# A change to a kernel

A Trainium2 kernel in raw Bass. Each change is traced through the code before it is run; then its result is given, and at the end why.

## The inputs

From the reference program:

~~~python
D_MODEL = 1024
BATCH = 1
SEQ = 256
DEPTH = 1
CHUNK = 64
Q_BLOCK = 128
SB_HEADS = 8
SB_HEAD_DIM = 64
DA_HEADS = 4
DA_HEAD_DIM = 64
SB_WIDTH = SB_HEADS * SB_HEAD_DIM
DA_WIDTH = DA_HEADS * 2 * DA_HEAD_DIM
IN_WIDTH = 3 * SB_WIDTH + 3 * DA_WIDTH
N_BRANCH = 2
ROPE_THETA = 500000.0
ROPE_DIM = DA_HEAD_DIM // 4
D_FF = ((8 * D_MODEL // 3 + 255) // 256) * 256
EPS = 1e-6
NEG_INF = -1e30
DEPTH_2 = 2
N_A = DEPTH_2 // 2
N_B = DEPTH_2 - N_A
RMS_EPS = 1e-6
FOX_HEADS = 16
FOX_HEAD_DIM = D_MODEL // FOX_HEADS
FOX_WIDTH = FOX_HEADS * FOX_HEAD_DIM
MLA_HEADS = 16
MLA_NOPE = 64
MLA_ROPE = 32
MLA_V = 64
KV_RANK = 4 * MLA_V
Q_RANK = 12 * MLA_V
ROPE_THETA_2 = 10000.0
D_FF_2 = ((8 * D_MODEL // 3 + 255) // 256) * 256
_drawn_inputs = setup_inputs
def setup_inputs(seed=0):
    out = dict(first_inputs(seed))
    for name, value in second_inputs(seed + 1).items():
        if name != "x":
            out[name + "_2"] = value
    return out
def setup_inputs(seed=0):
    import zlib
    import numpy as np
    out = dict(_drawn_inputs(seed))
    spreads = {}
    factors = {'g_q': 4.433,
     'g_k': 5.702,
     'lam_q1': 8.0,
     'lam_k2': 2.751,
     'g_sub': 4.644,
     'b_gate': 8.0,
     'g_ffn': 3.568,
     'attn_norm_2': 6.24,
     'ffn_norm_2': 3.477,
     'kv_norm_2': 8.0,
     'ckv_norm_2': 8.0,
     'cq_norm_2': 8.0,
     'final_norm_2': 2.785}
    for name, (base, spread) in spreads.items():
        noise = np.random.default_rng([zlib.crc32(name.encode()), seed]).standard_normal(out[name].shape)
        drawn = base * np.exp(spread * noise) if base else spread * noise
        out[name] = __import__('jax').numpy.asarray(drawn.astype(out[name].dtype))
    for name, factor in factors.items():
        out[name] = (out[name] * factor).astype(out[name].dtype)
    return out
~~~

## The kernel

This version passes the check below. Parts that the changes do not touch are left out, as marked.

~~~python
from contextlib import ExitStack
import numpy as np
import concourse.bass as bass
from concourse import mybir
P = 128
TOK = 256
D = 1024
NC = D // P
DFF = ((8 * D // 3 + 255) // 256) * 256
NG = DFF // 256
SLAB = 1024
SLOTS = 6
# ... lines 13 to 17 left out
HEADS = 16
# ... lines 19 to 22 left out
FOX = FFN1 + 6 * NG
FOXO = FOX + 24
# ... lines 25 to 46 left out
C_ID = 0
# ... lines 48 to 52 left out
C_TRIF = 768
C_MCHUNK = 1024
C_MCAUSAL = 1408
C_COS = 1792
C_SIN = 2048
C_COLS = 2304
# ... lines 59 to 65 stand in the diff
MLA_LAST = 14
def trunk(nc, xT_d, slab_d, vec_d, con_d, pos_d, out_d):
    f32, f32r, i32 = mybir.dt.float32, mybir.dt.float32r, mybir.dt.int32
    ALU, ACT = mybir.AluOpType, mybir.ActivationFunctionType
    with ExitStack() as ctx:
        def sb(name, shape, dt=f32):
            return ctx.enter_context(nc.sbuf_tensor(name, shape, dt))
        def sem(name):
            return ctx.enter_context(nc.semaphore(name))
        stage = sb("stage", [P, SLOTS, SLAB])
        w_hi = sb("w_hi", [P, SLOTS, SLAB], f32r)
        w_lo = sb("w_lo", [P, SLOTS, SLAB], f32r)
        xT = sb("xT", [P, NC, TOK])
        a_pair = sb("a_pair", [P, NC, 2 * TOK], f32r)
        a_hi, a_lo = a_pair[:, :, 0:TOK], a_pair[:, :, TOK:2 * TOK]
# ... lines 81 to 83 left out
        con = sb("con", [P, C_END])
# ... lines 85 to 87 left out
        r_col = sb("r_col", [P, 2])
# ... lines 89 to 91 left out
        forget = sb("forget", [P, 96])
# ... lines 93 to 98 left out
        tmp = sb("tmp", [P, 6, TOK])
        small = sb("small", [P, 64])
        bank = [ctx.enter_context(nc.psum_tensor(f"bank{i}", [P, 512], f32)) for i in range(8)]
# ... lines 102 to 111 left out
        fox_v = span(arena, 4096, 2048).rearrange("p (t n) -> p t n", t=2)
# ... lines 113 to 131 left out
        wf_split = sb("wf_split", [P, NC, 32], f32r)
        wf_hi, wf_lo = wf_split[:, :, 0:16], wf_split[:, :, 16:32]
        ident = span(con, C_ID, P)
# ... lines 135 to 146 left out
        hi_made, lo_made, slab_done = sem("hi_made"), sem("lo_made"), sem("slab_done")
        x_ready, ahi_ready, alo_ready = sem("x_ready"), sem("ahi_ready"), sem("alo_ready")
        bhi_ready, blo_ready = sem("bhi_ready"), sem("blo_ready")
        sum_done, r_ready, col_ready = sem("sum_done"), sem("r_ready"), sem("col_ready")
        qk_taken, v_taken = sem("qk_taken"), sem("v_taken")
# ... lines 152 to 169 left out
        wf_ready, wfhi_ready, f_done, f_abs, f_log, f_ready, c_done, pick_ready, chi_ready, decay_ready = (
            sem(n) for n in ("wf_ready", "wfhi_ready", "f_done", "f_abs", "f_log", "f_ready", "c_done", "pick_ready",
                             "chi_ready", "decay_ready"))
        s_done, s_taken, p_exp, p_ready, t_done, t_taken, o_done, o_hi, o_lo = (
            sem(n) for n in ("s_done", "s_taken", "p_exp", "p_ready", "t_done", "t_taken", "o_done", "o_hi", "o_lo"))
# ... lines 175 to 186 left out
        pick_clear, f_raw, f_turned = sem("pick_clear"), sem("f_raw"), sem("f_turned")
# ... lines 188 to 197 left out
        def gain(m, c):
            return span(vec, V_GAIN + 8 * m + c, 1)
        def half(b, i):
            return bank[b][:, i * TOK:(i + 1) * TOK]
        def acc(n):
# ... lines 203 to 211 stand in the diff
            k = (g - HEADS) // 2
            if g % 2:
                return bank[3 if 2 * k < MLA_ROWS else 4]
            return bank[6]
        GATE_BANK = (4, 2)
# ... lines 217 to 223 left out
        def pair_bank(side, j):
            return bank[(1, 0)[side] if j else 3]
        def da_swapped(side):
            return tmp[:, 2 * side:2 * side + 2, :]
# ... lines 228 to 241 left out
        def uq_bank(step):
            if step[0] == "R":
                return half(4 if int(step[1]) else 3, 0)
            pair = 2 * int(step[1]) + (step[0] == "B")
# ... lines 246 to 254 left out
        def _(sp):
# ... lines 256 to 264 left out
            sp.dma_start(con[:, :], con_d).then_inc(in_con, 16)
# ... lines 266 to 268 left out
            def load(n, at):
                m = n - SLOTS
                sp.wait_ge(lo_made, (uq_slab("B" + UQ_STEP[m][1]) if m in UQ_STEP else m) + 1)
                if n == GAP:
                    sp.dma_start(stage[:, n % SLOTS, 0:8], slab_d[at, :, 0:8]).then_inc(loaded[n % SLOTS], 16)
                else:
                    sp.dma_start(stage[:, n % SLOTS, :], slab_d[at]).then_inc(loaded[n % SLOTS], 16)
# ... lines 276 to 283 left out
            def ffn_loads(base, first=0):
                for n in range(base, base + 5):
                    load(n, n - first)
                with sp.Fori(0, NG - 1) as i:
                    for c, shift in enumerate((1, 1, -2, 0, 0, 0)):
                        n = base + 5 + c
                        sp.wait_ge(lo_made, i * SLOTS + (n + 1 - SLOTS))
                        sp.dma_start(stage[:, n % SLOTS, :],
                                     slab_d[bass.ds(i * SLOTS + (n + shift - first), 1)].rearrange("a p n -> p (a n)")
                                     ).then_inc(loaded[n % SLOTS], 16)
                load(base + 6 * NG - 1, base + 6 * NG - 1 - first)
            def swap_halves(side, j):
                if side:
                    sp.wait_ge(k_normed, j + 1)
                else:
                    sp.wait_ge(qk_taken, 16 if j else 12)
# ... lines 300 to 304 left out
                for head in (0, 64):
                    for to, at in ((head, head + 8), (head + 8, head)):
                        sp.dma_start(da_swapped(side)[to:to + 8, :, :], x[at:at + 8, :, :]).then_inc(rot_done[side], 16)
            for n in range(SLOTS, FFN1):
                load(n, n)
                if n == SLOTS + 2:
                    sp.wait_ge(g_clear, 1)
                    for head in (0, 64):
                        for to, at in ((head, head + 8), (head + 8, head)):
                            sp.dma_start(g_swapped[to:to + 8, :], vec_d[at:at + 8, V_GQ:V_GQ + 2]).then_inc(g_in, 16)
                if n - GATE in (3, 6, 9, 11):
# ... lines 316 to 322 stand in the diff
            for n in range(FFN2 + 6 * NG, FFN3):
                if n - UQ == 8:
                    rotary_rows(1, (0, 1))
                load(n, n + (0 if n < G0 else 4 if n < UK else -3 if n < GAP else -1))
                if n - UQ == 8:
# ... lines 328 to 331 left out
            for i, (c, count) in enumerate(OUT_PARTS[:-1]):
# ... lines 333 to 336 left out
        def _(pe):
            def mm(out, lhsT, rhs, start):
                return nc.tensor.matmul(out, lhsT, rhs, start=start, stop=True, skip_group_check=True)
            def by_weights(slot, col, out, x_hi, x_lo, start):
                hi, lo = w_hi[:, slot, col:col + P], w_lo[:, slot, col:col + P]
# ... lines 342 to 344 left out
            def by_tokens(hi, lo, out, x_hi, x_lo, start):
                mm(out, x_hi, hi, start)
                mm(out, x_lo, hi, False)
                return mm(out, x_hi, lo, False)
            def first_column_slabs(n, outs, m):
                pe.wait_ge(lo_made, n + len(outs))
                def product(i, k, low):
                    slot, w = (n + i) % SLOTS, slice(k * P, k * P + P)
                    if low:
                        return mm(outs[i], w_hi[:, slot, w], a_lo[:, k, :], False)
# ... lines 355 to 365 left out
                for ins in last:
                    ins.then_inc(slab_done, 1)
            def very_first_slabs():
                for i, ks in ((0, range(0, 4)), (0, range(4, 6)), (1, range(0, 4)), (0, range(6, 8)), (1, range(4, 8))):
                    for k in ks:
                        if k == 0:
                            pe.wait_ge(half_lo[i], 1)
                        if k == 4:
                            pe.wait_ge(lo_made, i + 1)
                        pe.wait_ge(alo_ready, k + 1)
                        last = by_weights(i, k * P, half(QK_BANK[i], 0), a_hi[:, k, :], a_lo[:, k, :], k == 0)
                    if ks[-1] == 7:
                        last.then_inc(slab_done, 1)
            def column_slab(n, slot, out, hi=a_hi, lo=a_lo, kv=False):
                pe.wait_ge(lo_made, n + 1)
# ... lines 381 to 384 left out
                last.then_inc(slab_done, 1)
            def row_slab(n, slot, x_hi, x_lo, first, free={}, order=range(NC), between=None):
                pe.wait_ge(lo_made, n + 1)
                for c in order:
                    if c in free:
                        pe.wait_ge(*free[c])
                    if between and c == 2:
                        between()
                    last = by_weights(slot, c * P, acc(c), x_hi, x_lo, first and c % 2 == 0)
                last.then_inc(slab_done, 1)
            def last_rows(n, xs, hi_ready, lo_ready, head=4):
# ... lines 396 to 399 left out
                x_hi, x_lo = xs[1]
                pe.wait_ge(*lo_ready[0])
                pe.wait_ge(lo_made, n + 1)
                for c in range(head):
                    by_weights(s0, c * P, acc(c), *xs[0], False)
                pe.wait_ge(*hi_ready[1])
                pe.wait_ge(lo_made, n + 2)
                for c in range(head):
                    mm(acc(c), w_hi[:, s1, c * P:c * P + P], x_hi, False)
                    mm(acc(c), w_lo[:, s1, c * P:c * P + P], x_hi, False)
                pe.wait_ge(*lo_ready[1])
                for c in range(head):
                    ended(c, mm(acc(c), w_hi[:, s1, c * P:c * P + P], x_lo, False))
                for c in range(head, NC):
                    for j, slot in enumerate((s0, s1)):
                        last = by_weights(slot, c * P, acc(c), *xs[j], False)
                        if c == NC - 1:
                            last.then_inc(slab_done, 1)
                    ended(c, last)
            def norm_sum(m):
                pe.wait_ge(in_con, 16)
                if m == 5:
                    last = add_index(m) + 6
                    pe.wait_ge(sq_added, last)
                    mm(half(7, 0), ones, sumsq[:, :], True)
                    pe.wait_ge(sq_made, last + 1)
                    mm(half(7, 0), ones, span(sq, last % 2 * TOK, TOK), False).then_inc(sum_done, 1)
                    return
                pe.wait_ge(sq_added, add_index(m) + 7)
                mm(half(7, 0), ones, sumsq[:, :], True).then_inc(sum_done, 1)
# ... lines 430 to 436 stand in the diff
                        first_column_slabs(n, [half(QK_BANK[i], 0) for i in range(2)], m)
                    elif first:
                        very_first_slabs()
                    elif J not in (0, 4) or c != 1:
                        column_slab(n, slot, qk_half(J, c))
                    return
                pe.wait_ge(lo_made, n + 1)
                if J and c == 4:
                    pe.wait_ge(v_taken, J)
                if J == 3 and c == 4:
                    pe.wait_ge(q_factor, 1)
                for k in range(4):
                    w = slice(k * TOK, (k + 1) * TOK)
                    for t in range(2):
                        x = (slice(None), 4 * (c - 4) + k, slice(t * P, t * P + P))
# ... lines 452 to 457 stand in the diff
                    pe.wait_ge(a_exp, 2 * c)
                rows = (slice(0, 64), slice(64, 128))
                for e, r in enumerate(rows):
                    mm(bank[6 + e][:, 0:256], sb_k[r, c, 0:P], sb_q[r, c, :], True)
                for e, r in enumerate(rows):
                    mm(bank[6 + e][:, 256:384], sb_k[r, c, P:TOK], sb_q[r, c, P:TOK], False).then_inc(z_done, 1)
            def sb_between(c):
# ... lines 465 to 467 left out
                for e in range(2):
                    b = bank[6 + e]
# ... lines 470 to 478 left out
            def pair_values(v, c, out, done):
                at = [(v[:, :, (2 * c + e) * 64:(2 * c + e + 1) * 64], out[64 * e:64 * e + 64, :]) for e in range(2)]
                for e, (w, o) in enumerate(at):
                    mm(o[:, 0:TOK], w[:, 0, :], soft_t[:, e, 0:256], True)
                for e, (w, o) in enumerate(at):
                    mm(o[:, P:TOK], w[:, 1, :], soft_t[:, e, 256:384], False).then_inc(done, 1)
            def sb_values(c):
                pe.wait_ge(v_taken, 2)
# ... lines 487 to 490 left out
            def da_norm_sum(i):
                side, j = PAIR_SUMS[i]
                pe.wait_ge(pair_sq, i + 1)
                if i == 0:
                    pe.wait_ge(v_taken, 3)
                if side:
                    mm(pair_bank(side, j)[:, :], con[:, C_PAIR:C_PAIR + P], sq[:, :], True).then_inc(pair_sum, 1)
# ... lines 498 to 517 left out
            def da_turn(h):
# ... lines 519 to 521 left out
                turn(soft_p[:, 0, :], bank[0]).then_inc(dt_done, 1)
            def da_values(h):
                pe.wait_ge(v_taken, 4)
# ... lines 525 to 535 left out
            def fox_scores(k):
                pe.wait_ge(qk_taken, 16 + 2 * (k + 1))
# ... lines 538 to 540 left out
                heads = [(soft_bank(2 * k + e), 2 * k + e, slice(64 * e, 64 * e + 64)) for e in range(2)]
# ... lines 542 to 544 left out
                for b, g, r in heads:
                    r = slice(r.start, r.start + 48)
# ... lines 547 to 560 left out
                        last = mm(soft_bank(HEADS + g)[:, out], mla_q[:, g, of_q], mla_k[:, g, of_k], out.start == 0)
                    last.then_inc(s_done, 1)
            def turned(g):
                pe.wait_ge(p_ready, g + 1)
                if g:
                    pe.wait_ge(t_taken, g)
# ... lines 567 to 573 stand in the diff
                pair_values(fox_v if k < 8 else mla_v, k % 8, half(5, 0), o_done)
            def attend(n):
                for at, steps in ((SB_AT, {3: sb_values, 0: sb_scores, 2: sb_between}),
                                  (DA_AT, {0: da_scores, 2: da_turn, 3: da_values, 5: da_out_sum})):
                    for lag, step in steps.items():
                        if n - lag in at:
                            step(at[n - lag])
                if n - 3 in FOX_AT:
                    outputs(FOX_AT[n - 3])
                if n in FOX_AT:
                    fox_scores(FOX_AT[n])
                if n - 1 in FOX_AT:
                    turned(2 * FOX_AT[n - 1])
                if n - 2 in FOX_AT:
                    turned(2 * FOX_AT[n - 2] + 1)
            def mla_attend(n):
                if n == MLA_LAST + 2:
                    outputs(15)
                elif n - 3 in MLA_AT and n != MLA_LAST + 3:
# ... lines 593 to 597 left out
                elif n - 2 in MLA_AT and n != MLA_LAST + 2:
# ... lines 599 to 603 left out
            def wide_slab(n, slot, out):
                pe.wait_ge(lo_made, n + 1)
# ... lines 606 to 609 left out
                last.then_inc(slab_done, 1)
            def ff(p):
                return ff_hi[:, p, :], ff_lo[:, p, :]
            def ffn_round(f, base, i, last=False):
                n, q = base - 1 + 6 * i, 22 * f + 2 * i
                slot = [(base - 1 + c) % SLOTS for c in range(6)]
                for p in range(2):
                    pe.wait_ge(gu_taken, q + p - 1)
                    wide_slab(n + 3 * p, slot[3 * p], bank[4 + 2 * p])
# ... lines 619 to 621 left out
                    else:
                        wide_slab(n + 3 * p + 1, slot[3 * p + 1], bank[5 + 2 * p])
                    if p == 0:
                        pe.wait_ge(fflo_ready, q)
                        row_slab(n + 2, slot[2], *ff(1), False)
# ... lines 627 to 631 left out
                row_slab(n + 5, slot[5], *ff(0), False)
            def ffn(f, base):
# ... lines 634 to 637 left out
                norm_sum(2 * f + 1)
                wide_slab(base + 2, (base + 2) % SLOTS, bank[6])
                pe.wait_ge(r_ready, 2 * f + 2)
                wide_slab(base + 3, (base + 3) % SLOTS, bank[7])
                pe.wait_ge(fflo_ready, q + 1)
                row_slab(base + 4, (base + 4) % SLOTS, *ff(0), True)
# ... lines 644 to 653 stand in the diff
                last_rows(base + NC - 2, *([of(NC - 2), of(NC - 1)] for of in (xs, hi_ready, lo_ready)), head)
            pe.wait_ge(warm_ready, 1)
            for _ in range(WARM):
                mm(half(7, 0), soft_t[:, 0, 0:P], soft_t[:, 0, 0:TOK], True)
            for J in range(2):
                for c in range(6):
                    n = SB + 6 * J + c
                    qkv_slab(J, c, n, 0)
                    if n == 4:
                        norm_sum(0)
            for J in range(2, 4):
                for c in range(6):
                    n = DA + 6 * (J - 2) + c
                    qkv_slab(J, c, n, 0)
                    if J == 3 and c in (0, 2):
                        da_norm_sum(c // 2)
                    attend(n)
            for c in range(16):
# ... lines 672 to 674 left out
                else:
                    pe.wait_ge(qk_taken, 16)
# ... lines 677 to 679 left out
                attend(n)
            for s in range(8):
# ... lines 682 to 691 left out
                pe.wait_ge(lo_made, n + 1)
                hi, lo, b = (ob_hi, ob_lo, branch_bank(s)) if side else (oa_hi, oa_lo, branch_bank(s))
                for e in range(2):
                    for k in range(4):
                        last = by_weights(n % SLOTS, k * TOK + e * P, half(b, e), hi[:, k, :], lo[:, k, :], k == 0)
                last.then_inc(slab_done, 1)
                attend(n)
# ... lines 699 to 731 stand in the diff
                if i >= 4:
                    pe.wait_ge(latlo_ready, i - 3)
                if i == 0:
                    first_column_slabs(n, [lat_bank(0), lat_bank(1)], 4)
                elif 2 <= i < 6:
                    column_slab(n, n % SLOTS, lat_bank(i))
                elif i >= 6:
                    column_slab(n, n % SLOTS, lat_bank(i), b_hi, b_lo, kv=i == 6)
                if i == 1:
                    norm_sum(4)
# ... lines 742 to 745 left out
            def keys_slab(e):
# ... lines 747 to 751 left out
                pe.wait_ge(lo_made, m + 1)
# ... lines 753 to 756 left out
                last.then_inc(slab_done, 1)
            def values_slab(e):
# ... lines 759 to 762 left out
                pe.wait_ge(lo_made, m + 1)
# ... lines 764 to 768 left out
                last.then_inc(slab_done, e - 1)
            def uq_step(step):
                n, out, pair = uq_slab(step), uq_bank(step), 2 * int(step[1]) + (step[0] == "B")
# ... lines 772 to 778 left out
                elif pair < 5:
                    pe.wait_ge(uv_taken, (1, 1, 2)[pair - 2])
                else:
                    pe.wait_ge(uq_nope, 2 * pair - 4)
                pe.wait_ge(lo_made, n + 1)
                for b in range(6):
                    last = by_weights(n % SLOTS, b * P, out, cq_hi[:, b, :], cq_lo[:, b, :], b == 0)
                last.then_inc(slab_done, 1)
# ... lines 787 to 800 left out
            for c in range(NC):
                pe.wait_ge(o_lo, 8 + c + 1)
# ... lines 803 to 809 left out
                else:
                    pe.wait_ge(lo_made, n + 1)
# ... lines 812 to 815 left out
                    last.then_inc(slab_done, 1)
# ... lines 817 to 829 left out
        def _(act):
# ... lines 831 to 835 left out
            def split_hi(n, slot, turn):
                act.wait_ge(loaded[slot], 16 * (turn + 1))
                nc.scalar.activation(w_hi[:, slot, :], stage[:, slot, :], ACT.Copy).then_inc(hi_made, 1)
            def next_hi(n):
                m = n + SLOTS
                if m < NSLAB:
                    act.wait_ge(slab_done, n + 1)
# ... lines 843 to 849 left out
                    else:
                        cols = (slice(None), m % SLOTS, slice(0, 8 if m == GAP else SLAB))
                        hi, raw = w_hi[cols], stage[cols]
                    nc.scalar.activation(hi, raw, ACT.Copy).then_inc(hi_made, 1)
            def inverse_rms(out, sums, count):
                chain(nc.scalar.activation(out, sums, ACT.Ln, scale=1.0 / count, bias=eps[0:out.shape[0], :]))
                return nc.scalar.activation(out, out, ACT.Exp, scale=-0.5)
            def inverse_root(t):
                chain(nc.scalar.activation(t, t, ACT.Ln))
                return nc.scalar.activation(t, t, ACT.Exp, scale=-0.5)
            def log1p_exp(t, sign=1.0):
                chain(nc.scalar.activation(t, t, ACT.Exp, scale=sign))
# ... lines 862 to 873 left out
            def norm_start(m):
                for c in range(NC):
                    act.wait_ge(x_ready, 8 * (m - 1) + c + 1)
                    nc.scalar.activation(a_hi[:, c, :], xT[:, c, :], ACT.Copy, scale=gain(m, c)
                                         ).then_inc(ahi_ready, 1)
                    squares(m, (c,))
            def norm_end(m):
                act.wait_ge(sum_done, m + 1)
# ... lines 882 to 892 stand in the diff
                act.wait_ge(slab_done, DQ + i + 1)
                if i == 6:
                    act.wait_ge(latsum_done, 1)
                if i in (0, 6):
                    nc.scalar.activation(sumsq[:, :], raw, ACT.Square).then_inc(sq_first, 1)
                else:
                    square(raw, add_index(5) - 6 + (i - 1 if i < 6 else 5))
                nc.scalar.activation(hi, raw, ACT.Copy, scale=g).then_inc(lathi_ready, 1)
            def sb_log(c):
                for e in range(2):
                    act.wait_ge(z_done, 2 * c + e + 1)
                    t = soft_s[:, e, :]
                    chain(nc.scalar.activation(t, bank[6 + e][:, 0:384], ACT.Abs))
                    log1p_exp(t, -1.0).then_inc(z_log, 1)
            def sb_high(c):
                for e in range(2):
# ... lines 909 to 911 left out
                    nc.scalar.activation(sp_hi[:, e, 0:384], soft_p[:, e, :], ACT.Copy).then_inc(sp_high, 1)
            def sb_exp(c):
                for e in range(2):
                    act.wait_ge(incl_done, 2 * c + e + 1)
                    nc.scalar.activation(soft_t[:, e, :], bank[6 + e][:, 0:384], ACT.Exp).then_inc(a_exp, 1)
            def sb_out(c):
                act.wait_ge(sbo_done, 2 * c + 2)
                nc.scalar.activation(oa_hi[:, c, :], half(5, 0), ACT.Copy).then_inc(sbo_hi, 1)
            def da_exp(h):
                act.wait_ge(ds_taken, h + 1)
                for e in range(2):
                    for t, cols in enumerate((slice(0, 128), slice(128, 384))):
                        i = 2 * e + t
                        last = nc.scalar.activation(soft_p[:, e, cols], soft_s[:, e, cols], ACT.Exp,
                                                    scale=q_scale[:, 4 * h + i:4 * h + i + 1],
                                                    bias=s_neg[:, i:i + 1], accum_out=s_sum[:, i:i + 1])
                last.then_inc(ds_exp, 1)
            def da_turned(h):
                act.wait_ge(dt_done, h + 1)
                nc.scalar.activation(soft_t[:, h % 2, :], bank[0][:, 0:384], ACT.Copy).then_inc(dt_taken, 1)
            def da_squares(h):
                act.wait_ge(do_done, h + 1)
                nc.scalar.activation(o_raw[:, h % 2, :], half(5, 0), ACT.Copy).then_inc(osq_made, 1)
# ... lines 935 to 937 left out
            def da_out_norm(h):
# ... lines 939 to 941 left out
                inverse_rms(tmp[:, 4, :], half(1, 0), -P).then_inc(dr_ready, 1)
            def da_out(h):
                act.wait_ge(dn_ready, h + 1)
                nc.scalar.activation(ob_hi[:, h, :], tmp[:, 5, :], ACT.Copy).then_inc(do_hi, 1)
            def exps(g):
                act.wait_ge(s_taken, g + 1)
                for t, cols in enumerate((slice(0, 128), slice(128, 384))):
                    i = 2 * (g % 2) + t
                    last = nc.scalar.activation(soft_p[:, g % 2, cols], soft_s[:, g % 2, cols], ACT.Exp,
                                                scale=0.125 if g < HEADS else rq_col[:, t:t + 1],
                                                bias=s_neg[:, i:i + 1], accum_out=s_sum[:, i:i + 1])
                last.then_inc(p_exp, 1)
            def turned(g):
                act.wait_ge(t_done, g + 1)
                nc.scalar.activation(soft_t[:, g % 2, :], bank[7][:, 0:384], ACT.Copy).then_inc(t_taken, 1)
            def out_hi(k):
                act.wait_ge(o_done, 2 * k + 2)
                nc.scalar.activation((fo_hi if k < 8 else mo_hi)[:, k % 8, :], half(5, 0), ACT.Copy).then_inc(o_hi, 1)
            def attend(n):
                for at, steps_ in ((SB_AT, {3: sb_out, 2: sb_exp, 0: sb_log}),
                                   (DA_AT, {3: da_squares, 2: da_turned, 5: da_out_norm, 6: da_out, 0: da_exp})):
                    for lag, step in steps_.items():
                        if n - lag in at:
                            step(at[n - lag])
                if n - 3 in FOX_AT:
                    out_hi(FOX_AT[n - 3])
                if n - 2 in FOX_AT:
                    turned(2 * FOX_AT[n - 2] + 1)
                if n - 1 in FOX_AT:
                    turned(2 * FOX_AT[n - 1])
                if n in FOX_AT:
                    exps(2 * FOX_AT[n])
                    exps(2 * FOX_AT[n] + 1)
# ... lines 975 to 991 left out
            def rows_out(base):
                for n in range(base, base + NC):
                    next_hi(n) if n < base + NC - 2 else None
                    attend(n)
                attend(base + NC)
                attend(base + NC + 1)
            def silu(q, p, scaled, count):
                act.wait_ge(scaled, count)
                nc.scalar.activation(tmp[:, 2 + p, :], tmp[:, p, :], ACT.Silu).then_inc(silu_ready, 1)
            def ff_high(q, p):
                act.wait_ge(ff_made, q + 1)
                nc.scalar.activation(ff_hi[:, p, :], tmp[:, 4 + p, :], ACT.Copy).then_inc(ffhi_ready, 1)
            def low_out(n, i):
                act.wait_ge(slab_done, n + 1)
                nc.scalar.activation(low[:, i, :], half(4 + (0, 2, 1, 3)[i], 1), ACT.Copy).then_inc(low_taken, 1)
            def ffn_first(f, base):
                q = 22 * f
                for c in range(5):
# ... lines 1010 to 1026 left out
                    act.wait_ge(slab_done, n + 1)
                    split_hi(n + SLOTS, n % SLOTS, n // SLOTS + 1)
            def ffn_round(f, base, i, last=False):
                for c in range(5 if last else 6):
# ... lines 1031 to 1041 left out
                    if not last or n + SLOTS < NSLAB:
                        act.wait_ge(slab_done, n + 1)
# ... lines 1044 to 1060 left out
            def x_hi(c):
                nc.scalar.activation(a_hi[:, c, :], xT[:, c, :], ACT.Copy, scale=gain(0, c)).then_inc(ahi_ready, 1)
# ... lines 1063 to 1071 left out
            for n in range(DA):
# ... lines 1073 to 1075 left out
                if n == 8:
                    act.wait_ge(in_vec, 16)
                    nc.scalar.activation(wf_hi, wf, ACT.Copy).then_inc(wfhi_ready, 1)
# ... lines 1079 to 1081 left out
            def pair_squares(i):
                side, j = PAIR_SUMS[i]
                act.wait_ge(qk_taken, 16 if j else 12)
                nc.scalar.activation(sq[:, :], da_pair(side, j), ACT.Square).then_inc(pair_sq, 1)
            def keys_factor(j):
# ... lines 1087 to 1089 left out
                inverse_rms(tmp[:, 4:6, :].rearrange("p c t -> p (c t)"), pair_bank(1, j)[:, :], 64).then_inc(k_factor, 1)
# ... lines 1091 to 1093 left out
            for n in range(DA, GATE):
# ... lines 1095 to 1101 left out
                if n == DA:
                    nc.scalar.activation(tri, con[:, C_TRI:C_TRI + 2 * P], ACT.Copy).then_inc(tri_made, 1)
# ... lines 1104 to 1116 left out
            for c in range(16):
# ... lines 1118 to 1125 left out
                attend(n)
            nc.scalar.preload_act_table_set("sigmoid_and_others")
            for s in range(8):
                gates_out(2 * s)
                attend(BRANCH + s)
                next_hi(BRANCH + s)
                j, side = branch(s)
                if side:
                    act.wait_ge(mix_ready, j + 1)
                    nc.scalar.activation(b_hi[:, 2 * j:2 * j + 2, :], gates[:, 2 * j:2 * j + 2, :], ACT.Copy
                                         ).then_inc(mhi_ready, 1)
            nc.scalar.preload_act_table_set("natural_log_exp_and_others")
            rows_out(WOUT)
# ... lines 1139 to 1142 left out
            next_hi(after_ffn[0])
            next_hi(after_ffn[0] + 1)
            for n in range(FOX, FOXO):
                if n == FOX + 2:
                    norm_end(2)
# ... lines 1148 to 1155 stand in the diff
                    act.wait_ge(pick_ready, 4)
                    for r in (0, 64):
                        last = nc.scalar.activation(decay[r:r + 16, :], bank[7][0:16, 128:512], ACT.Copy)
                    last.then_inc(chi_ready, 1)
                attend(n)
            rows_out(FOXO)
            after_rows(FOXO, 3)
# ... lines 1163 to 1166 left out
            for i in range(9):
                n = DQ + i
                if i < 4:
                    for c in (2 * i, 2 * i + 1):
                        nc.scalar.activation(b_hi[:, c, :], xT[:, c, :], ACT.Copy, scale=gain(7, c)
# ... lines 1172 to 1187 left out
            def values_out(e):
                act.wait_ge(slab_done, UV + e - 1)
# ... lines 1190 to 1194 left out
            def uq_nope_out(step):
                pair = 2 * int(step[1]) + (step[0] == "B")
                act.wait_ge(slab_done, uq_slab(step) + 1)
# ... lines 1198 to 1222 left out
            for c in range(NC):
                act.wait_ge(x_ready, 8 * 5 + c + 1)
                nc.scalar.activation(squared[:, c, :], xT[:, c, :], ACT.Square).then_inc(fin_squared, 1)
                for i in {5: (0,), 7: (6, 7)}.get(c, ()):
                    nc.scalar.activation(gained[:, i, :], xT[:, i, :], ACT.Copy, scale=gain(6, i)).then_inc(fin_made, 1)
# ... lines 1228 to 1232 left out
        def _(dve):
# ... lines 1234 to 1244 left out
            def split_lo(n, slot):
                dve.wait_ge(hi_made, n + 1)
                minus_hi(w_lo[:, slot, :], stage[:, slot, :], w_hi[:, slot, :]).then_inc(lo_made, 1)
            def next_lo(n):
                m = n + SLOTS - LAG
                if m < NSLAB:
# ... lines 1251 to 1257 left out
                    minus_hi(*parts).then_inc(lo_made, 1)
            def scaled_lo(out, x, g, hi):
                return nc.vector.scalar_tensor_tensor(out, x, g, hi.bitcast(f32), ALU.mult, ALU.subtract)
            def acc_ready(m, c, last_slab):
                if c < NC - 2:
                    dve.wait_ge(acc_done, 3 * (m - 1) + c // 2 + 1)
                else:
                    dve.wait_ge(slab_done, last_slab + 1)
# ... lines 1266 to 1268 left out
            def norm_start(m, last_slab):
                def low(c):
                    dve.wait_ge(ahi_ready, 8 * m + c + 1)
                    scaled_lo(a_lo[:, c, :], xT[:, c, :], gain(m, c), a_hi[:, c, :]).then_inc(alo_ready, 1)
# ... lines 1273 to 1284 left out
            def column(count):
                dve.wait_ge(in_con, 16)
                dve.wait_ge(r_ready, count)
                diagonal(r_col, rB, o_raw[:, 1, :]).then_inc(col_ready, 1)
            def qk_out(J, c, n):
# ... lines 1290 to 1293 left out
                dve.wait_ge(slab_done, n + 1)
                dve.wait_ge(r_ready, 1 if J < 4 else 3)
                if c < 2 and J < 2:
                    nc.vector.scalar_tensor_tensor(q[:, chunk, :], src, 0.125, rB[:, :], ALU.mult, ALU.mult
                                                   ).then_inc(qk_taken, 1)
                else:
                    times((q, k)[of][:, chunk, :], src, rB[:, :]).then_inc(qk_taken, 1)
# ... lines 1301 to 1349 left out
            def da_out_low(h):
                dve.wait_ge(do_hi, h + 1)
                minus_hi(ob_lo[:, h, :], tmp[:, 5, :], ob_hi[:, h, :]).then_inc(do_lo, 1)
# ... lines 1353 to 1373 left out
            def out_low(k):
                hi, lo = (fo_hi, fo_lo) if k < 8 else (mo_hi, mo_lo)
                dve.wait_ge(o_hi, k + 1)
                minus_hi(lo[:, k % 8, :], half(5, 0), hi[:, k % 8, :]).then_inc(o_lo, 1)
# ... lines 1378 to 1385 left out
            def attend(n):
                for at, step, lag in ((SB_AT, sb_out, 3), (DA_AT, da_out, 6), (DA_AT, da_probs, 1), (DA_AT, da_max, 0)):
                    if n - lag in at and (step is not da_probs or at[n - lag]):
                        step(at[n - lag])
                if n - 3 in FOX_AT:
                    out_low(FOX_AT[n - 3])
                if n in FOX_AT:
                    maxima(2 * FOX_AT[n])
                    maxima(2 * FOX_AT[n] + 1)
# ... lines 1395 to 1407 left out
            def rows_out(base):
                for n in range(base, base + NC + 2):
                    attend_first(n)
                    if n < base + NC - 2:
                        next_lo(n)
                    attend(n)
# ... lines 1414 to 1420 left out
            def gate(q, p, lows):
                both_halves(tmp[:, p, :], 4 + 2 * p, p, lows + 1).then_inc(gu_taken, 1)
                dve.wait_ge(gu_taken, q + 1)
                times(tmp[:, p, :], tmp[:, p, :], rB[:, :]).then_inc(gu_scaled, 1)
            def plain_gate(n, q):
                dve.wait_ge(slab_done, n + 1)
                times(tmp[:, 0, :], half(4, 0), rB[:, :]).then_inc(gu_taken, 1)
            def silu_out(q, p):
                dve.wait_ge(silu_ready, q + 1)
                times(tmp[:, p, :], tmp[:, 2 + p, :], rB[:, :]).then_inc(silu_scaled, 1)
            def up(q, p, lows, ups):
                both_halves(tmp[:, 4 + p, :], 5 + 2 * p, 2 + p, lows + 2).then_inc(up_taken, 1)
                dve.wait_ge(up_taken, ups + 1)
                dve.wait_ge(silu_scaled, q + 1)
                times(tmp[:, 4 + p, :], tmp[:, 4 + p, :], tmp[:, p, :]).then_inc(ff_made, 1)
            def plain_up(n, q, p):
                dve.wait_ge(slab_done, n + 1)
# ... lines 1438 to 1440 left out
            def ff_low(q, p):
                dve.wait_ge(ffhi_ready, q + 1)
                minus_hi(ff_lo[:, p, :], tmp[:, 4 + p, :], ff_hi[:, p, :]).then_inc(fflo_ready, 1)
# ... lines 1444 to 1487 left out
            def half_split_lo(n, second):
# ... lines 1489 to 1493 left out
                minus_hi(w_lo[:, n, cols], stage[:, n, cols], w_hi[:, n, cols]).then_inc(lo_made if second else half_lo[n], 1)
            def x_lo(c):
                dve.wait_ge(ahi_ready, c + 1)
                scaled_lo(a_lo[:, c, :], xT[:, c, :], gain(0, c), a_hi[:, c, :]).then_inc(alo_ready, 1)
# ... lines 1498 to 1524 left out
            minus_hi(wf_lo, wf, wf_hi).then_inc(wf_ready, 1)
            sign, sine = small[:, 6:7], con[:, C_SIN:C_SIN + TOK]
            nc.vector.tensor_tensor_reduce(out=tmp[:, 4, 0:P], in0=con[:, C_ROT:C_ROT + P], in1=con[:, C_NEG:C_NEG + P],
                                           scale=1.0, scalar=0.0, op0=ALU.mult, op1=ALU.add, accum_out=sign
# ... lines 1529 to 1573 left out
            for c in range(16):
# ... lines 1575 to 1584 left out
                dve.wait_ge(slab_done, n + 1)
# ... lines 1586 to 1594 left out
            for s in range(8):
# ... lines 1596 to 1602 left out
                dve.wait_ge(slab_done, n + 1)
                times(gated, bank[branch_bank(s)][:, :].rearrange("p (c t) -> p c t", t=TOK), gated
# ... lines 1605 to 1609 left out
                attend(n)
# ... lines 1611 to 1613 left out
            for r in (0, 64):
                last = nc.vector.tensor_copy(inv_freq[r:r + 64, :], con[64:128, C_COLS + 1:C_COLS + 2])
# ... lines 1616 to 1621 left out
            chain(minus_abs(cos_arg, ang))
            nc.vector.tensor_scalar(cos_arg, cos_arg, 1.5707964, None, ALU.add)
            nc.vector.tensor_scalar(arg, ang, 3.1415925, -3.1415925, ALU.min, ALU.max).then_inc(trig_arg, 1)
            rows_out(WOUT)
            after_rows(WOUT, 1)
# ... lines 1627 to 1633 stand in the diff
                    for i in range(3):
                        qk_out(4, i, FOX + i)
                if n == FOX + 4:
                    dve.wait_ge(f_raw, 1)
                    column(3)
                    times(tmp[0:32, 0, :], bank[7][0:32, TOK:2 * TOK], rB[0:32, :]).then_inc(f_turned, 1)
                if n == FOX + 5:
                    dve.wait_ge(f_done, 1)
                    for part in range(2):
                        for t in range(2):
                            out = forget[:, 16 * t:16 * t + 16]
                            last = nc.vector.tensor_tensor(
                                out, bank[7][:, 32 * t + 16 * part:32 * t + 16 * part + 16],
                                out if part else span(vec, V_BF, 16), ALU.add)
                        chain(last)
                    minus_abs(forget[:, 32:64], forget[:, 0:32]).then_inc(f_abs, 1)
                next_lo(n)
                if n == FOX + 5:
                    dve.wait_ge(f_log, 1)
                    nc.vector.scalar_tensor_tensor(forget[:, 64:96], forget[:, 0:32], 0.0, forget[:, 32:64],
                                                   ALU.min, ALU.subtract).then_inc(f_ready, 1)
                if n >= FOX + 3 and c < 4:
                    qk_out(J, c, n)
                if n == FOX + 5:
                    dve.wait_ge(chi_ready, 1)
                    for a in (0, 64):
                        minus_hi(decay[a + 32:a + 48, :], bank[7][0:16, 128:512], decay[0:16, :]
                                 ).then_inc(decay_ready, 1)
                attend(n)
            rows_out(FOXO)
            after_rows(FOXO, 3)
# ... lines 1665 to 1671 left out
            for i in range(9):
# ... lines 1673 to 1688 left out
                if i == 8:
                    b = lat_bank(8)
                    dve.wait_ge(slab_done, n + 1)
# ... lines 1692 to 1698 left out
            def keys_out(e):
                dve.wait_ge(latr_ready, 2)
                dve.wait_ge(slab_done, UK + e + 1)
# ... lines 1702 to 1709 left out
            def uq_rope_out(g):
                dve.wait_ge(slab_done, uq_slab(f"R{g}") + 1)
# ... lines 1712 to 1759 left out
        def _(pool):
# ... lines 1761 to 1764 left out
            def add_squares(start, count, first):
                pool.wait_ge(sq_first, first)
# ... lines 1767 to 1774 left out
            nc.gpsimd.memset(tmp[:, 0:4, :], 0.0).then_inc(swap_clear, 1)
# ... lines 1776 to 1790 left out
            for m in range(1, 5):
                add_squares(add_index(m), 7, m + 1)
                if m == 1:
                    pool.wait_ge(slab_done, WOUT + NC)
# ... lines 1795 to 1797 left out
                    for a in range(0, P, 32):
                        nc.gpsimd.tensor_copy(pick[a:a + 16, :], ident[a:a + 16, a:a + 16]).then_inc(pick_ready, 1)
# ... lines 1800 to 1805 left out
def _constants():
    con = np.zeros((P, C_END), np.float32)
# ... lines 1808 to 1811 left out
    half = ROPE_DIM // 2
# ... lines 1813 to 1833 left out
    con[64:, C_COLS + 1] = np.tile(inv, 4)
# ... lines 1835 to 1908 left out
~~~

## The check

Each version is built for the chip and then run in the instruction-level simulator with its race detector on. The run must end, and the outputs must be finite and agree with the reference within bounds. A version can fail by a data race, a semaphore race, a deadlock, NaN or inf, wrong values, a read of memory that it has not written, or a refusal by the build. The simulator fills memory that was never written with NaN and refuses most reads of bytes that still belong to an earlier tile. The race detector takes semaphore waits and drains, with what follows from them, as order. Queue order serves between TensorE's matmuls and transposes, except in the row-tile case below; on another engine it does not order a compute instruction's write after an earlier compute instruction's read, whatever the distance. It also counts as data races, when nothing orders them, two engines on one PSUM bank and 32-partition quadrant, reads included; two matmuls from different row tiles of one tiling mode into one bank and quadrant; and two Pool instructions in which different Q7 cores both read or both write the same 16 partitions, the cores being counted from each operand's start partition. A wait on an engine's compute instruction covers its earlier compute instructions. Most reads of SBUF or PSUM bytes last written under another tensor's name are refused, padding included.

## Change 1, to the kernel above

~~~diff
--- before.py
+++ after.py
@@ -59,7 +59,7 @@
 C_END = 2307
 SB_AT = {DA + 3 * c: c for c in range(4)}
 DA_AT = {GATE + 1 + 3 * h: h for h in range(4)}
-FOX_AT = {FOX + s: k for k, s in enumerate((6, 8, 10, 12, 15, 17, 21, 23))}
+FOX_AT = {FOX + s: k for k, s in enumerate((6, 8, 10, 12, 17, 19, 22, 24))}
 MLA_STEPS = "V0 V1 R1 A1 B1 R2 A2 B2 R3 A3 B3".split()
 MLA_ROWS = len(MLA_STEPS)
 MLA_AT = {2 * k: k for k in range(8)}
@@ -203,9 +203,19 @@
             return half(n // 2, n % 2)
         QK_BANK, V_BANK = (4, 0, 1, 2), 3
         def qk_half(J, c):
-            if J > 4 and c == 0:
-                return half(2, 1)
-            return half(QK_BANK[c], 0)
+            if J < 4 or J == 4 and c < 2:
+                return half(QK_BANK[c], 0)
+            if J == 4:
+                return half(*((1, 0), (5, 1))[c - 2])
+            return half(c % 2, 0)
+        FOX_V_BANK = (3, 2)
+        def fox_part(n):
+            pair, p = divmod(n - FOX, 12)
+            if p < 4:
+                return 4 + 2 * pair, p
+            if p < 8:
+                return 4 + 2 * pair + p % 2, 4 + (p - 4) // 2
+            return 5 + 2 * pair, p - 8
         def soft_bank(g):
             if g < HEADS:
                 return bank[4 if g % 2 else 6]
@@ -316,7 +326,8 @@
                     swap_halves(*((0, 0), (1, 0), (0, 1), (1, 1))[(3, 6, 9, 11).index(n - GATE)])
             ffn_loads(FFN1)
             for n in range(FOX, FOXO):
-                load(n, n + {1: 1, 2: -1}.get((n - FOX) % 6, 0))
+                J, c = fox_part(n)
+                load(n, FOX + 6 * (J - 4) + (0, 2, 1, 3, 4, 5)[c])
             for n in range(FOXO, FFN2):
                 load(n, n)
             ffn_loads(FFN2)
@@ -430,7 +441,9 @@
             def qkv_slab(J, c, n, m):
                 slot = n % SLOTS
                 if c < 4:
-                    if J:
+                    if J > 4:
+                        pe.wait_ge(qk_taken, 4 * J + c - 1)
+                    elif J:
                         pe.wait_ge(qk_taken, 4 * J + c - 3)
                     first = J in (0, 4) and c == 0
                     if first and J:
@@ -452,6 +465,23 @@
                         last = by_tokens(w_hi[:, slot, w], w_lo[:, slot, w], half(V_BANK, t), a_hi[x], a_lo[x],
                                          c == 4 and k == 0 and t == 0)
                 last.then_inc(slab_done, 1)
+            def fox_values(n):
+                p = (n - FOX) % 12
+                first = n - p % 2
+                slots = slice(first % SLOTS, first % SLOTS + 2)
+                if p % 2 == 0:
+                    pe.wait_ge(lo_made, n + 2)
+                if p == 4:
+                    pe.wait_ge(v_taken, 4 if n < FOX + 12 else 5)
+                for k in (0, 1) if p % 2 == 0 else (2, 3):
+                    w = slice(k * TOK, (k + 1) * TOK)
+                    for t in range(2):
+                        x = (slice(None), 4 * ((p - 4) // 2) + k, slice(t * P, t * P + P))
+                        out = bank[FOX_V_BANK[t]][:, :].rearrange("p (j n) -> p j n", j=2)
+                        last = by_tokens(w_hi[:, slots, w], w_lo[:, slots, w], out, a_hi[x], a_lo[x],
+                                         p == 4 and k == 0)
+                if p % 2:
+                    last.then_inc(slab_done, 2)
             def sb_scores(c):
                 pe.wait_ge(qk_taken, 8)
                 if c:
@@ -567,7 +597,7 @@
                 turn(soft_p[:, g % 2, :], bank[7]).then_inc(t_done, 1)
             def outputs(k):
                 if k < 8:
-                    pe.wait_ge(v_taken, 4 + k // 2 + 1)
+                    pe.wait_ge(v_taken, 5 + k // 4)
                 pe.wait_ge(t_taken, 2 * k + 2)
                 if k:
                     pe.wait_ge(o_lo, k)
@@ -644,10 +674,10 @@
                 with pe.Fori(1, NG - 1) as i:
                     ffn_round(f, base, i)
                 ffn_round(f, base, NG - 1, last=True)
-            def rows_out(base, xs, hi_ready, lo_ready, free={}, head=4):
+            def rows_out(base, xs, hi_ready, lo_ready, free={}, head=4, order=range(NC)):
                 for c in range(NC - 2):
                     pe.wait_ge(*lo_ready(c))
-                    row_slab(base + c, (base + c) % SLOTS, *xs(c), c == 0, {} if c else free)
+                    row_slab(base + c, (base + c) % SLOTS, *xs(c), c == 0, {} if c else free, range(NC) if c else order)
                     attend(base + c)
                 for n in range(base + NC - 2, base + NC + 2):
                     attend(n)
@@ -699,33 +729,36 @@
             rows_out(WOUT, lambda c: (b_hi[:, c, :], b_lo[:, c, :]), lambda c: (mhi_ready, c // 2 + 1),
                      lambda c: (mlo_ready, c // 2 + 1), head=2)
             ffn(0, FFN1)
-            for J in range(4, 8):
-                for c in range(6):
-                    n = FOX + 6 * (J - 4) + c
+            for n in range(FOX, FOXO):
+                J, c = fox_part(n)
+                if c < 4:
                     qkv_slab(J, c, n, 2)
-                    if n == FOX + 1:
-                        pe.wait_ge(wf_ready, 1)
-                        for k in range(NC):
-                            mm(bank[7][0:32, TOK:2 * TOK], wf_split[:, k, :], a_hi[:, k, :], k == 0)
-                            last = mm(bank[7][0:32, TOK:2 * TOK], wf_split[:, k, :], a_lo[:, k, :], False)
-                        last.then_inc(f_raw, 1)
-                    if n == FOX + 2:
-                        norm_sum(2)
-                    if n == FOX + 4:
-                        pe.wait_ge(f_turned, 1)
-                        for t in range(2):
-                            last = nc.tensor.transpose(bank[7][:, 32 * t:32 * t + 32],
-                                                       tmp[0:32, 0, t * P:(t + 1) * P], ident[0:32, 0:32])
-                        last.then_inc(f_done, 1)
-                    if n == FOX + 5:
-                        pe.wait_ge(f_ready, 1)
-                        out = bank[7][0:16, 256:512]
-                        mm(bank[7][0:16, 128:256], forget[:, 64:80], con[:, C_TRIF:C_TRIF + P], True)
-                        mm(out, forget[:, 64:80], con[:, C_TRIF:C_TRIF + TOK], True)
-                        mm(out[:, P:TOK], forget[:, 80:96], con[:, C_TRIF:C_TRIF + P], False).then_inc(c_done, 1)
-                    attend(n)
+                else:
+                    fox_values(n)
+                if n == FOX + 1:
+                    pe.wait_ge(wf_ready, 1)
+                    for k in range(NC):
+                        mm(bank[7][0:32, TOK:2 * TOK], wf_split[:, k, :], a_hi[:, k, :], k == 0)
+                        last = mm(bank[7][0:32, TOK:2 * TOK], wf_split[:, k, :], a_lo[:, k, :], False)
+                    last.then_inc(f_raw, 1)
+                if n == FOX + 2:
+                    norm_sum(2)
+                if n == FOX + 4:
+                    pe.wait_ge(f_turned, 1)
+                    for t in range(2):
+                        last = nc.tensor.transpose(bank[7][:, 32 * t:32 * t + 32],
+                                                   tmp[0:32, 0, t * P:(t + 1) * P], ident[0:32, 0:32])
+                    last.then_inc(f_done, 1)
+                if n == FOX + 5:
+                    pe.wait_ge(f_ready, 1)
+                    out = bank[7][0:16, 256:512]
+                    mm(bank[7][0:16, 128:256], forget[:, 64:80], con[:, C_TRIF:C_TRIF + P], True)
+                    mm(out, forget[:, 64:80], con[:, C_TRIF:C_TRIF + TOK], True)
+                    mm(out[:, P:TOK], forget[:, 80:96], con[:, C_TRIF:C_TRIF + P], False).then_inc(c_done, 1)
+                attend(n)
             rows_out(FOXO, lambda c: (fo_hi[:, c, :], fo_lo[:, c, :]), lambda c: (o_hi, c + 1),
-                     lambda c: (o_lo, c + 1), free={0: (qk_taken, 32), 6: (v_taken, 8)})
+                     lambda c: (o_lo, c + 1), free={0: (qk_taken, 31), 2: (qk_taken, 32), 4: (v_taken, 6)},
+                     order=(0, 1, 4, 5, 6, 7, 2, 3))
             ffn(1, FFN2)
             for i in range(9):
                 n = DQ + i
@@ -882,11 +915,17 @@
                 inverse_rms(rB[:, :], half(7, 0), D).then_inc(r_ready, 1)
             def v_out(J, v, n):
                 act.wait_ge(slab_done, n + 1)
-                act.wait_ge(col_ready, 1 if J < 4 else 2)
-                j = J % 2 if J < 4 else J - 4
+                act.wait_ge(col_ready, 1)
                 for t in range(2):
-                    last = nc.scalar.activation(v[:, t, j * TOK:(j + 1) * TOK], half(V_BANK, t), ACT.Copy,
+                    last = nc.scalar.activation(v[:, t, J % 2 * TOK:(J % 2 + 1) * TOK], half(V_BANK, t), ACT.Copy,
                                                 scale=r_col[:, t:t + 1])
+                last.then_inc(v_taken, 1)
+            def fox_v_out(pair, n):
+                act.wait_ge(slab_done, n + 1)
+                act.wait_ge(col_ready, 2)
+                for t in range(2):
+                    last = nc.scalar.activation(fox_v[:, t, 512 * pair:512 * pair + 512], bank[FOX_V_BANK[t]][:, :],
+                                                ACT.Copy, scale=r_col[:, t:t + 1])
                 last.then_inc(v_taken, 1)
             def latent_split(i):
                 raw, (g, hi, _) = lat_bank(i), latent(i)
@@ -1148,8 +1187,8 @@
                 if n == FOX + 5:
                     act.wait_ge(f_abs, 1)
                     log1p_exp(forget[:, 32:64]).then_inc(f_log, 1)
-                if (n - FOX) % 6 == 5:
-                    v_out(4 + (n - FOX) // 6, fox_v, n)
+                if (n - FOX) % 12 == 7:
+                    fox_v_out((n - FOX) // 12, n)
                 next_hi(n)
                 if n == FOX + 5:
                     act.wait_ge(c_done, 1)
@@ -1627,7 +1666,7 @@
             ffn(0, FFN1)
             for n in range(FOX, FOXO):
                 attend_first(n)
-                J, c = 4 + (n - FOX) // 6, (n - FOX) % 6
+                J, c = fox_part(n)
                 if n == FOX + 1:
                     dve.wait_ge(trig_ready, 2)
                 if n == FOX + 3:
~~~

### Trace

1. Hunks in order.
 - `FOX_AT`: pairs 4 to 7 move to FOX+17, 19, 22, 24.
 - `qk_half`: J=4 uses (4,0), (0,0), (1,0), (5,1). J above 4 alternates banks 0 and 1, half 0.
 - `FOX_V_BANK`, `fox_part`: V goes to banks 3 and 2, whole; 12 steps per pair of J.
 - `load`: DRAM index from `fox_part`.
 - `qkv_slab`: `qk_taken` wait is 4J+c-1 for J>4.
 - `fox_values`: new PE step on two slots at once, `slab_done` by 2.
 - `outputs`: `v_taken` wait 5 + k//4.
 - `rows_out`: an order for the first row slab, new `free`.
 - PE, ACT and DVE loops: follow `fox_part`; `fox_v_out` replaces `v_out` at p=7.

2. Slab order. Offsets 0..3 are (4,0..3). Offsets 4, 5, 6, 7 are (4,4), (5,4), (4,5), (5,5), and 8..11 are (5,0..3). The load of offset 5 takes FOX+6+4 = FOX+10, and offset 1 takes FOX+2, as `{1: 1, 2: -1}` did before. Offset 23 is (7,3), which takes FOX+21. Every slab of J 4..7 is loaded once.

3. Slots in `fox_values`. Does `slice(first % SLOTS, first % SLOTS + 2)` run past slot 5? It does only if `first` is odd modulo 6. `first` is FOX+4, +6, +16 or +18. FOX is `FFN1 + 6 * NG`; FFN1's definition is left out, but the printed phases before it have 12, 12, 16, 8 and 8 slabs, so FOX would be 122 and the starts 0, 2, 0, 2. The slices hold two slots each.

4. Arithmetic of `fox_values`. p=4 does k 0,1 on chunks 0,1; p=5 does k 2,3 on chunks 2,3; p=6 and p=7 do chunks 4..7. Each matmul has lhsT [128,128] and rhs [128,2,256], and writes 512 fp32, exactly one bank, the limit the Trainium skill gives for one matmul. `start` is set only at p=4, k=0, first of the three products, once per bank, so it clears that whole bank before any partial sum is in it. Slot `first` holds the even J, landing in columns 0:256, which matches `fox_v[:, t, 512*pair:...]`. TensorE reads SBUF and writes PSUM, and partitions stay in dim 0.

5. Weight readiness and reuse. p even waits `lo_made` n+2, covering both slabs; p odd uses the same slots. ACT's `next_hi(n)` overwrites slot n only after `slab_done` n+1. For FOX+4 that count comes with the +2 at FOX+5, after the last matmul on both slots. DVE's w_lo write follows `hi_made`, hence the same wait. Only PE raises `slab_done` and it does so in order; the jump from FOX+4 to FOX+6 can only delay a waiter.

6. Can the delayed count make a cycle? At FOX+4 PE waits `f_turned`, which needs DVE step FOX+4: `f_raw` from PE step FOX+1 and `r_ready` 3 from ACT step FOX+2. Neither needs the count FOX+5. ACT stalls in `next_hi(FOX+4)` until PE's `fox_values(FOX+5)`, which stands ahead of `pe.wait_ge(f_ready, 1)`; ACT then reaches `f_abs` and gives `f_log`. At FOX+6 PE runs `fox_scores(0)`, whose printed wait is qk_taken 18, while ACT is held in `next_hi(FOX+6)`; PE goes on to FOX+7 and releases it. At FOX+16 no attend step falls. At FOX+18 PE runs `turned(8)`, needing p_ready 9. ACT's `exps(8)` is in `attend(FOX+17)`, past `next_hi(FOX+17)`, which FOX+17's +2 releases.

7. The remaining part of that path is DVE's probabilities, in `attend_first` or nearby, whose body is left out. `next_lo(18)` handles slab FOX+24-LAG. With LAG at least 1 its hi is made by ACT step FOX+17 or earlier. LAG's value is not printed, though its use in `n + SLOTS - LAG` marks it as a lag. The early wait for n+2 needs DVE step n-5+LAG, which is before step n for a LAG up to 4. No cycle appears on the printed lines.

8. QK banks. J=5 waits 19, 20, 21, 22. c=0 reuses bank 0 from (4,1), taken at 18. c=1 reuses bank 1 from (4,2), taken at 19. c=2 reuses bank 0 from (5,0), taken at 21. c=3 reuses bank 1 from (5,1), taken at 22. J=6 c=0 waits 23, exactly (5,2). J=7 c=0 waits 27, exactly (6,2). DVE's reads in each bank therefore precede the next PE write.

9. Bank 5 is now shared: (4,3) in half 1, read by DVE at FOX+3, and `half(5, 0)` written by `outputs(0)` at FOX+9. Could PE write while DVE still reads the other half? At FOX+9 PE first runs `qkv_slab(5, 1)` with wait 4·5+1-1 = 20, which is (4,3)'s own count. The sharing is closed. Before FOX+3, bank 5 held ffn up results; these were read before the ff rows, the x update and the a_lo values that the FOX products need.

10. V banks. Banks 2 and 3 were acc(4..7). By FOX+4 PE has used all eight a_lo chunks, each following the DVE update of xT from its accumulator. The second pair starts at FOX+16 behind `v_taken` 5, ACT's read of pair 0. In ACT, `last.then_inc(v_taken, 1)` covers the t=0 copy too, since a wait on an engine's compute instruction covers its earlier compute instructions. `col_ready` 2 guards r_col, from `column(3)` at DVE FOX+4.

11. Consumers. `fox_scores(k)` needs 18+2k: pair 2 at FOX+10 needs 22, from (5,1) at FOX+9; pair 3 at FOX+12 needs 24, from FOX+11; pair 4 at FOX+17 needs 26, from FOX+13; pair 5 at FOX+19 needs 28, from FOX+15; pair 6 at FOX+22 needs 30, from FOX+21; pair 7 at FOXO needs 32, from FOX+23. `outputs(0)` at FOX+9 needs v_taken 5, from ACT FOX+7. `outputs(4)` at FOX+20 needs 6, from ACT FOX+19. A pair of J covers 512 columns, eight heads, k in groups of four, which matches `k // 4`.

12. Rows. Bank 0's last QK is (7,2), count 31; bank 1's is (7,3), count 32. acc(4) waits v_taken 6 and stands ahead of 5, 6, 7 in the order. Each even acc precedes its odd partner, so `first and c % 2 == 0` clears each bank once, first. `outputs(6)` falls at FOXO+1 and `outputs(7)` at FOXO+3; rows 6 and 7 come only in `last_rows`, after all attends. Row c=5 needs o_lo 6, from FOX+22.

13. Weighing. No fault is found on the printed lines. The riskiest new access is bank 5 half 1 for (4,3) beside `half(5, 0)`, closed by `pe.wait_ge(qk_taken, 4 * J + c - 1)` at FOX+9. Remaining risk lies in the left-out `attend_first` and LAG, and in the three-dimensional matmul operands. The forecast is a pass.

Verdict before the run: it passes the check (chance of passing: 85 in 100).

### Result

The version passed the check. It also gave the right result on a Trainium2 chip.

## Why change 1 passed

A near version failed with a data race:

~~~text
PsumBankConflict: PSUM bank conflict (core 0): DVE READ(bank0) and the earlier PE WRITE(bank0) both use PSUM bank 0, partitions 0-31, and nothing orders them: the earlier instruction is PE instruction #2974 and engine DVE is only synchronized with PE instructions through #2958.
Prior Instruction I-3006 :  PE Matmult out=[dt.float32@bank0_set+256:[[512, 128], [1, 256]]] in=[dt.float32r@a_pair_set+1024:[[4096, 128], [1, 256]], dt.float32r@w_lo_set+256:[[6144, 128], [1, 128]]] start_tensor_calc=False stop_tensor_calc=True tile_size=(128, 128) tile_position=(0, 0) 
[cut]
~~~

From that version to this one:

~~~diff
--- before.py
+++ after.py
@@ -206,5 +206,7 @@
             if J < 4 or J == 4 and c < 2:
                 return half(QK_BANK[c], 0)
-            return half(*((1, 1), (0, 0), (0, 1), (1, 0))[c])
+            if J == 4:
+                return half(*((1, 0), (5, 1))[c - 2])
+            return half(c % 2, 0)
         FOX_V_BANK = (3, 2)
         def fox_part(n):
@@ -440,5 +442,7 @@
                 slot = n % SLOTS
                 if c < 4:
-                    if J:
+                    if J > 4:
+                        pe.wait_ge(qk_taken, 4 * J + c - 1)
+                    elif J:
                         pe.wait_ge(qk_taken, 4 * J + c - 3)
                     first = J in (0, 4) and c == 0
@@ -671,8 +675,8 @@
                     ffn_round(f, base, i)
                 ffn_round(f, base, NG - 1, last=True)
-            def rows_out(base, xs, hi_ready, lo_ready, free={}, head=4):
+            def rows_out(base, xs, hi_ready, lo_ready, free={}, head=4, order=range(NC)):
                 for c in range(NC - 2):
                     pe.wait_ge(*lo_ready(c))
-                    row_slab(base + c, (base + c) % SLOTS, *xs(c), c == 0, {} if c else free)
+                    row_slab(base + c, (base + c) % SLOTS, *xs(c), c == 0, {} if c else free, range(NC) if c else order)
                     attend(base + c)
                 for n in range(base + NC - 2, base + NC + 2):
@@ -754,5 +758,6 @@
                 attend(n)
             rows_out(FOXO, lambda c: (fo_hi[:, c, :], fo_lo[:, c, :]), lambda c: (o_hi, c + 1),
-                     lambda c: (o_lo, c + 1), free={0: (qk_taken, 32), 4: (v_taken, 6)})
+                     lambda c: (o_lo, c + 1), free={0: (qk_taken, 31), 2: (qk_taken, 32), 4: (v_taken, 6)},
+                     order=(0, 1, 4, 5, 6, 7, 2, 3))
             ffn(1, FFN2)
             for i in range(9):
~~~

The easiest place to break is a DVE read of one Q/K product while PE writes the next into another half of the same bank. The stated check counts two engines on one PSUM bank and 32-partition quadrant as a race, reads included, and the PSUM page says such collisions also harm a run.

The near version put J>4 at `((1, 1), (0, 0), (0, 1), (1, 0))[c]`, so c=1 and c=2 shared bank 0. Its wait, `4 * J + c - 3`, gave 19 for (5,2), while (5,1) is not taken until 22. The message shows PE writing `bank0_set+256`, which is half 1, from slot 0 of `w_lo`, against a DVE read of bank 0. With the printed phase lengths FOX is 122, so slot 0 and c=2 first meet at FOX+10. The pair is likely the write of (5,2) and the read of (5,1).

Now `return half(c % 2, 0)` puts neighbours in different banks, and `pe.wait_ge(qk_taken, 4 * J + c - 1)` holds PE until the second Q/K product back is taken, which from (5,2) on is the previous one in that bank: (5,2) waits 21, the count of (5,0). For J=4 the third product goes to bank 1, clear of (4,1) in bank 0, and the fourth to bank 5.

The trace in hindsight. The forecast was right. Step 8 decided it: its waits 19, 20, 21, 22 and the reuse counts 18, 19, 21, 22 recount correctly, as do 23 and 27. Step 13 named bank 5 as the riskiest access; the near run instead broke on bank 0, which step 8 had already closed. Steps 7, 9 and 10 rested partly on left-out lines: LAG, `attend_first`, the earlier users of bank 5 and the update of xT. Step 3 inferred FOX as 122. The pass settles the doubts about `attend_first`, LAG and the three-dimensional operands in the simulator, and the separate chip run gave the right result too.

To carry over. When a change moves matmul outputs among PSUM halves, list by whole bank the reader of the previous product, and check that the writer's wait count reaches that reader's increment. Putting neighbours in different banks does not replace that wait; it lets the wait stop one product earlier.
